# Two-layer transformer trunk with four attention kinds and gated feed-forward

A Trainium2 kernel in Tile, and a series of changes to it. Each change is traced through the code, then its result is given.

The kernel keeps the activations transposed in `x_all` and streams the weights as 1024-column blocks; `run_ahead` issues the DMA of each block after block 0, and ScalarE and VectorE split it into a `hi` and a `lo` half for TensorE. Each pass of a product loop consumes one block and then calls `tick()`, which advances one generator step on each of the queues `evacs`, `background` and `spare`, so PSUM evacuation, attention and the forget gate are written between the matmuls. Early inputs (`x_all`, `con`, `vecs`) are loaded beside the first weight blocks through the `beside` table, except the first pair of `x_all` and the columns of `vecs` below `V_GF`, which are loaded directly at the start. PSUM is split between tag `mm` for the products and tag `at` for the rest and for the up products of `ffn`, with four slots each. Data dependencies between tiles order the engines, and the order of generator steps decides which instruction is written first.

## The inputs

The reference program's inputs, by name, type and shape:

~~~text
x: float32 [1, 256, 2048]
w_in: float32 [2, 2048, 6148]
b_fgate: float32 [2, 4]
w_out: float32 [2, 2048, 2048]
diff_lq1: float32 [2, 64]
diff_lk1: float32 [2, 64]
diff_lq2: float32 [2, 64]
diff_lk2: float32 [2, 64]
diff_subln: float32 [2, 128]
attn_norm: float32 [2, 2048]
w_gate: float32 [2, 2048, 5632]
w_up: float32 [2, 2048, 5632]
w_down: float32 [2, 5632, 2048]
ffn_norm: float32 [2, 2048]
final_norm: float32 [2048]
~~~

## The kernel

This version passes the check below.

~~~python
import math
from collections import deque
from contextlib import ExitStack
import numpy as np
import concourse.bass as bass
import concourse.tile as tile
from concourse import mybir
from concourse._compat import with_exitstack
F32 = mybir.dt.float32
F32R = mybir.dt.float32r
BF16 = mybir.dt.bfloat16
AF = mybir.ActivationFunctionType
ALU = mybir.AluOpType
AX = mybir.AxisListType.X
PSUM = bass.MemoryType.PSUM
P = 128
D = 2048
S = 256
DEPTH = 2
WARM = 12
NH = 4
HD = 128
GW = NH * HD
NJ = D // P
FFN = 5632
NF = FFN // P
NFP = NF // 2
EPS = 1e-6
SUB_EPS = 1e-5
NEG = -3.0e38
ORDER = ("diff", "moba", "fox", "sb")
COL0 = {"fox": 0, "moba": 3 * GW + NH, "diff": 6 * GW + NH, "sb": 9 * GW + NH}
FG0 = 3 * GW
HEAD0 = {"fox": 0, "moba": 4, "diff": 8, "sb": 12}
def pair_columns(name, which, hp):
    c0 = COL0[name] + (0 if which == "q" else GW) + hp * 2 * HD
    base = c0 + np.arange(2 * HD).reshape(2, HD)
    if name == "moba":
        h = base.reshape(2, 2, 64)
        return h.transpose(1, 0, 2).reshape(-1)
    if name == "diff":
        h = base.reshape(2, 2, 2, 32)
        return h.transpose(2, 0, 1, 3).reshape(-1)
    return base.reshape(-1)
C_COS = {"moba": 0, "diff": 512}
C_ID = 1024
C_ONE = C_ID + P
C_U = C_ONE + P
C_TRI = C_U + P
C_SL = C_TRI + P
C_NU = C_SL + P
C_NONE = C_NU + P
C_MQ = C_NONE + P
C_MK = C_MQ + P
C_ALL = C_MK + P
def constants():
    c = np.zeros((P, C_ALL), np.float32)
    pos = np.arange(S, dtype=np.float32)
    for name, dim in (("moba", HD), ("diff", HD // 2)):
        inv = (1.0 / (np.float32(10000.0) ** (np.arange(0, dim, 2, dtype=np.float32) / np.float32(dim)))).astype(np.float32)
        ang = (pos[:, None] * inv[None, :]).astype(np.float32)
        r = P // (dim // 2)
        c[:, C_COS[name]:C_COS[name] + S] = np.tile(np.cos(ang).T, (r, 1))
        c[:, C_COS[name] + S:C_COS[name] + 2 * S] = np.tile(np.sin(ang).T, (r, 1))
    i = np.arange(P)[:, None]
    j = np.arange(P)[None, :]
    for at, m in ((C_ID, i == j), (C_ONE, i == i + 0 * j), (C_U, i > j), (C_TRI, i <= j), (C_SL, i < j)):
        c[:, at:at + P] = m
    c[:, C_NU:C_NU + P] = -1.0 * (i >= j)
    c[:, C_NONE:C_NONE + P] = -1.0
    c[:, C_MQ:C_MQ + P] = np.where(j > i, NEG, 0.0)
    c[:, C_MK:C_MK + P] = np.where(j <= i, NEG, 0.0)
    return c
V_GA, V_GF, V_WF, V_SUB, V_B, V_LAM = 0, 16, 32, 96, 97, 104
V_LAYER = V_LAM + 4 * 64
V_FIN = DEPTH * V_LAYER
V_ALL = V_FIN + 16
def lay_out(inp):
    x_t = np.ascontiguousarray(inp["x"][0].T.reshape(NJ, P, S).transpose(1, 0, 2))
    vec = np.zeros((P, V_ALL), np.float32)
    blocks = np.empty((sum(n for _, _, n in plan()), P, 1024), np.float32)
    at = 0
    def put(w, rows, cols, wide):
        nonlocal at
        m = w[rows][:, cols] if not isinstance(cols, slice) else w[rows, cols]
        k = 1024 // wide
        nb = m.shape[0] // (k * P)
        blocks[at:at + nb] = m.reshape(nb, k, P, wide).transpose(0, 2, 1, 3).reshape(nb, P, 1024)
        at += nb
    every = slice(None)
    for l in range(DEPTH):
        v = vec[:, l * V_LAYER:(l + 1) * V_LAYER]
        v[:, V_GA:V_GA + 16] = inp["attn_norm"][l].reshape(16, P).T
        v[:, V_GF:V_GF + 16] = inp["ffn_norm"][l].reshape(16, P).T
        v[:, V_WF:V_WF + 64] = inp["w_in"][l][:, FG0:FG0 + NH].reshape(16, P, NH).transpose(1, 0, 2).reshape(P, 64)
        v[:, V_SUB] = inp["diff_subln"][l]
        v[:, V_B:V_B + NH] = inp["b_fgate"][l]
        for n, name in enumerate(("diff_lq1", "diff_lk1", "diff_lq2", "diff_lk2")):
            v[:, V_LAM + 64 * n:V_LAM + 64 * (n + 1)] = inp[name][l]
        for kind, what, nb in plan():
            if what[0] != l:
                continue
            if kind == "pair":
                put(inp["w_in"][l], every, pair_columns(*what[1:]), 256)
            elif kind == "v":
                c0 = COL0[what[1]] + 2 * GW
                put(inp["w_in"][l], every, slice(c0, c0 + GW), 512)
            elif kind == "out":
                order = np.concatenate([HEAD0[g] * P + np.arange(GW) for g in ORDER])
                put(inp["w_out"][l], order, np.arange(what[1] * 256, what[1] * 256 + 256), 256)
            elif kind == "ffn":
                c = slice(what[1] * 256, what[1] * 256 + 256)
                for kb in range(4):
                    rows = slice(kb * 512, kb * 512 + 512)
                    put(inp["w_gate"][l], rows, c, 256)
                    put(inp["w_up"][l], rows, c, 256)
            else:
                put(inp["w_down"][l], every, slice(what[1] * 256, what[1] * 256 + 256), 256)
    vec[:, V_FIN:V_FIN + 16] = inp["final_norm"].reshape(16, P).T
    return {"x_t": x_t, "vec": vec, "w": blocks, "consts": constants()}
def plan():
    out = []
    for l in range(DEPTH):
        for g in ORDER:
            pairs = [("pair", (l, g, which, hp), 4) for which in ("q", "k") for hp in range(2)]
            v = [("v", (l, g), 8)]
            out += v + pairs if g == ORDER[0] else pairs + v
        out += [("out", (l, c), 4) for c in range(8)]
        out += [("ffn", (l, c), 8) for c in range(NFP)]
        out += [("down", (l, c), 11) for c in range(8)]
    return out
@with_exitstack
def trunk(ctx: ExitStack, tc: tile.TileContext, x_t, vec, w, consts, y_t):
    nc = tc.nc
    V, A, G, T = nc.vector, nc.scalar, nc.gpsimd, nc.tensor
    cp = ctx.enter_context(tc.tile_pool(name="cp", bufs=1))
    big = ctx.enter_context(tc.tile_pool(name="big", bufs=1))
    wp = ctx.enter_context(tc.tile_pool(name="wp", bufs=3))
    tp = ctx.enter_context(tc.tile_pool(name="tp", bufs=2))
    ps = ctx.enter_context(tc.tile_pool(name="ps", bufs=4, space=PSUM))
    ctx.enter_context(tc.manual_schedule())
    n_blocks = sum(n for _, _, n in plan())
    raws, halves = {}, {}
    RAW, SPLIT = 4, 3
    def load(b):
        raws[b] = wp.tile([P, 1024], F32, name=f"raw{b}", tag="raw", bufs=RAW)
        nc.sync.dma_start(raws[b], w[b])
    def split_parts(b, parts=1):
        raw = raws.pop(b)
        hi = wp.tile([P, 1024], F32R, name=f"hi{b}", tag="hi", bufs=SPLIT)
        lo = wp.tile([P, 1024], F32R, name=f"lo{b}", tag="lo", bufs=SPLIT)
        n = 1024 // parts
        for i in range(parts):
            c = slice(i * n, i * n + n)
            A.activation(hi[:, c], raw[:, c], AF.Copy)
            V.tensor_tensor(lo[:, c], raw[:, c], hi[:, c].bitcast(F32), op=ALU.subtract)
            yield
        halves[b] = (hi, lo)
    def split(b):
        for _ in split_parts(b):
            pass
    vecs = cp.tile([P, V_ALL], F32, name="vecs")
    x_all = big.tile([P, NJ, S], F32, name="x_all")
    xs = [x_all[:, j] for j in range(NJ)]
    con = cp.tile([P, C_ALL], F32, name="con")
    nc.scalar.dma_start(vecs[:, :V_GF], vec[:, :V_GF])
    beside = {b: [(x_all[:, 2 * b:2 * b + 2], x_t[:, 2 * b:2 * b + 2])] for b in range(1, NJ // 2)}
    for b, (to, of, c0, c1) in enumerate([(con, consts, C_ID, C_ALL), (con, consts, 512, C_ID), (con, consts, 0, 512),
                                          (vecs, vec, V_GF, V_ALL)]):
        beside[NJ // 2 + b] = [(to[:, c0:c1], of[:, c0:c1])]
    raws[0] = wp.tile([P, 1024], F32, name="raw0", tag="raw", bufs=RAW)
    for j in range(2):
        nc.sync.dma_start(xs[j], x_t[:, j])
        nc.sync.dma_start(raws[0][:, j * 512:j * 512 + 512], w[0][:, j * 512:j * 512 + 512])
    loaded, done_split = 1, 0
    def run_ahead(b):
        nonlocal loaded, done_split
        while done_split < min(b + SPLIT, n_blocks):
            while loaded < min(done_split + RAW, n_blocks):
                for to, of in beside.get(loaded, ()):
                    nc.sync.dma_start(to, of)
                load(loaded)
                loaded += 1
            if done_split < NJ // 2:
                parts = split_parts(done_split, 1 if done_split else 2)
                for j in range(2 * done_split, 2 * done_split + 2):
                    halves_of_x(j, vcol(0, V_GA + j))
                    next(parts, None)
                for _ in parts:
                    pass
            else:
                split(done_split)
            done_split += 1
    def cst(at, n=P):
        return con[:, at:at + n]
    ident = cst(C_ID)
    id_bf = cp.tile([P, P], BF16, name="id_bf")
    mq_bf = cp.tile([P, P], BF16, name="mq_bf")
    mk_bf = cp.tile([P, P], BF16, name="mk_bf")
    def vcol(l, at, n=1):
        return vecs[:, l * V_LAYER + at:l * V_LAYER + at + n]
    evacs, background, spare = deque(), deque(), deque()
    def step(queue):
        if queue:
            try:
                next(queue[0])
            except StopIteration:
                queue.popleft()
                return step(queue)
    def tick():
        step(evacs)
        step(background)
        step(spare)
    def drain(queue):
        while queue:
            step(queue)
    xh = {}
    state = {}
    def new_norm():
        state["acc"] = tp.tile([P, S], F32, name="acc", tag="acc", bufs=1)
    def square_sum(j):
        if j == 0:
            A.activation(state["acc"], xs[0], AF.Square)
        else:
            sq = tp.tile([P, S], F32, name="sq", tag="sq")
            A.activation(sq, xs[j], AF.Square)
            G.tensor_tensor(state["acc"], state["acc"], sq, op=ALU.add)
    def halves_of_x(j, gain, E=V):
        xh[j] = big.tile([P, 2 * S], F32R, name=f"xh{j}", tag=f"xh{j}")
        A.activation(xh[j][:, :S], xs[j], AF.Copy, scale=gain)
        E.scalar_tensor_tensor(xh[j][:, S:], xs[j], gain, xh[j][:, :S].bitcast(F32), op0=ALU.mult, op1=ALU.subtract)
    def inv_sqrt(out, v, n):
        t = tp.tile([P, 2, 8], F32, name="isq", tag="isq")
        A.activation(t[:, 0, :n], v, AF.Ln)
        A.activation(t[:, 0, :n], t[:, 0, :n], AF.Exp, scale=-0.5)
        V.tensor_tensor(t[:, 1, :n], t[:, 0, :n], t[:, 0, :n], op=ALU.mult)
        V.tensor_tensor(t[:, 1, :n], t[:, 1, :n], v, op=ALU.mult)
        V.tensor_scalar(t[:, 1, :n], t[:, 1, :n], -0.5, 1.5, op0=ALU.mult, op1=ALU.add)
        V.tensor_tensor(out, t[:, 0, :n], t[:, 1, :n], op=ALU.mult)
    def diag_product(cols):
        diag = tp.tile([P, 2, P], F32, name="diag", tag="diag", bufs=1)
        pbc = ps.tile([P, 512], F32, name="pbc", tag="at")
        for t in range(2):
            V.tensor_scalar(diag[:, t], ident, cols[:, t:t + 1], None, op0=ALU.mult)
            T.matmul(pbc[:, t * P:(t + 1) * P], cst(C_ONE), diag[:, t], start=t == 0, stop=t == 1)
        return pbc
    def norm_steps():
        acc = state["acc"]
        pst = ps.tile([P, 512], F32, name="pss", tag="at")
        for t in range(2):
            T.matmul(pst[:, t:t + 1], acc[:, t * P:(t + 1) * P], cst(C_ONE, 1), start=t == 0, stop=t == 1)
        yield
        v = tp.tile([P, 2], F32, name="v", tag="nv")
        V.tensor_scalar(v, pst[:, :2], 1.0 / D, EPS, op0=ALU.mult, op1=ALU.add)
        rcol = tp.tile([P, 2], F32, name="rcol", tag="rcol")
        inv_sqrt(rcol, v, 2)
        yield
        pbc = diag_product(rcol)
        rbc = tp.tile([P, S], F32, name="rbc", tag="rbc", bufs=1)
        A.activation(rbc, pbc[:, :S], AF.Copy)
        state["rcol"], state["rbc"] = rcol, rbc
    def attn_norm_steps(l):
        yield from norm_steps()
        rbc = state["rbc"]
        rope = tp.tile([P, 4, S], F32, name="rope", tag="rope", bufs=1)
        for n in range(4):
            V.tensor_tensor(rope[:, n], con[:, n * S:(n + 1) * S], rbc, op=ALU.mult)
        state["rope"] = {"moba": (rope[:, 0], rope[:, 1]), "diff": (rope[:, 2], rope[:, 3])}
    block = 0
    def pair_product(src):
        nonlocal block
        out = ps.tile([P, 2, S], F32, name="pp", tag="mm")
        for kb in range(4):
            run_ahead(block)
            hi, lo = halves.pop(block)
            for kk in range(4):
                k = kb * 4 + kk
                xk = src[k]
                for c in range(2):
                    at = kk * 256 + c * P
                    T.matmul(out[:, c], hi[:, at:at + P], xk[:, S:], start=k == 0 and c == 0, stop=False)
                    T.matmul(out[:, c], lo[:, at:at + P], xk[:, :S], start=False, stop=False)
                    T.matmul(out[:, c], hi[:, at:at + P], xk[:, :S], start=False, stop=k == NJ - 1 and c == 1)
            block += 1
            tick()
        return out
    def v_product():
        nonlocal block
        outs = [ps.tile([P, GW], F32, name=f"pv{t}", tag="mm") for t in range(2)]
        for kb in range(8):
            run_ahead(block)
            hi, lo = halves.pop(block)
            for kk in range(2):
                k = kb * 2 + kk
                wh, wl = hi[:, kk * GW:(kk + 1) * GW], lo[:, kk * GW:(kk + 1) * GW]
                for t in range(2):
                    xhi, xlo = xh[k][:, t * P:(t + 1) * P], xh[k][:, S + t * P:S + (t + 1) * P]
                    T.matmul(outs[t], xlo, wh, start=k == 0, stop=False)
                    T.matmul(outs[t], xhi, wl, start=False, stop=False)
                    T.matmul(outs[t], xhi, wh, start=False, stop=k == NJ - 1)
            block += 1
            tick()
        return outs
    def product(sources, n_b, tags=("mm",), split_halves=True):
        nonlocal block
        outs = [[ps.tile([P, 2 * S], F32, name=f"po{c}", tag=t) for c in range(2)] for t in tags]
        for kb in range(n_b):
            for n in range(len(tags)):
                run_ahead(block)
                hi, lo = halves.pop(block)
                for kk in range(4):
                    k = kb * 4 + kk
                    xk = sources(k)
                    for c in range(2):
                        at = kk * 256 + c * P
                        end = k == 4 * n_b - 1
                        if split_halves:
                            T.matmul(outs[n][c], hi[:, at:at + P], xk, start=k == 0, stop=False)
                            T.matmul(outs[n][c][:, S:], lo[:, at:at + P], xk[:, :S], start=False, stop=end)
                        else:
                            o = outs[n][c][:, :S]
                            T.matmul(o, hi[:, at:at + P], xk[:, S:], start=k == 0, stop=False)
                            T.matmul(o, lo[:, at:at + P], xk[:, :S], start=False, stop=False)
                            T.matmul(o, hi[:, at:at + P], xk[:, :S], start=False, stop=end)
                block += 1
                tick()
        return outs
    heads = {}
    def tmp(n, shape, name):
        return big.tile(shape, F32, name=name, tag=f"t{n}")
    def rope_pair(name, out, hp, pp):
        cos, sin = state["rope"][name]
        mc = tp.tile([P, 2, S], F32, name="mc", tag="mc", bufs=1)
        ms = tp.tile([P, 2, S], F32, name="ms", tag="ms", bufs=1)
        V.tensor_tensor(mc, pp, cos[:, None, :].to_broadcast([P, 2, S]), op=ALU.mult)
        V.tensor_tensor(ms, pp, sin[:, None, :].to_broadcast([P, 2, S]), op=ALU.mult)
        n = 64 if name == "moba" else 32
        yield
        for i in range(P // n):
            if i * n == 64:
                yield
            r = slice(i * n, (i + 1) * n)
            h = 2 * hp + i * n // 64
            to = 0 if name == "moba" else 64 * (i % 2)
            V.tensor_tensor(out[to:to + n, h], mc[r, 0], ms[r, 1], op=ALU.subtract)
            V.tensor_tensor(out[to + n:to + 2 * n, h], mc[r, 1], ms[r, 0], op=ALU.add)
    def plain_pair(out, hp, pp, scale):
        rbc = state["rbc"][:, None, :].to_broadcast([P, 2, S])
        if scale is None:
            V.tensor_tensor(out[:, 2 * hp:2 * hp + 2], pp, rbc, op=ALU.mult)
        else:
            V.scalar_tensor_tensor(out[:, 2 * hp:2 * hp + 2], pp, scale, rbc, op0=ALU.mult, op1=ALU.mult)
        yield
    def softmax_steps(scores, scale, p0, p1, rs, pair_scale=None):
        s0, s1 = scores
        mx = tp.tile([P, 8], F32, name="mx", tag="mx")
        n = 4 // len(s0)
        for i, s in enumerate(s0):
            V.tensor_reduce(mx[:, n * i:n * i + n], s, axis=AX, op=ALU.max, negate=True)
        for i in range(2):
            V.tensor_reduce(mx[:, 4 + 2 * i:6 + 2 * i], s1[i], axis=AX, op=ALU.max, negate=True)
        if scale != 1.0:
            V.tensor_scalar(mx, mx, scale, None, op0=ALU.mult)
        yield
        sums = tp.tile([P, 8], F32, name="sums", tag="sums")
        for u in range(4):
            A.activation(p0[:, u], s0[u // n][:, u % n], AF.Exp, bias=mx[:, u:u + 1], scale=scale, accum_out=sums[:, u:u + 1])
        yield
        for u in range(4):
            A.activation(p1[:, u], s1[u // 2][:, u % 2], AF.Exp, bias=mx[:, 4 + u:5 + u], scale=scale,
                         accum_out=sums[:, 4 + u:5 + u])
        yield
        V.reciprocal(rs, sums)
    def transpose_steps(p0, p1, units, t0, t1):
        a = ps.tile([P, 2, S], F32, name="pta", tag="at")
        b = ps.tile([P, 2, P], F32, name="ptb", tag="at")
        for i, u in enumerate(units):
            T.transpose(a[:, i, :P], p0[:, u], ident)
            T.transpose(a[:, i, P:], p1[:, u, :P], ident)
            T.transpose(b[:, i], p1[:, u, P:], ident)
        yield
        A.activation(t0, a, AF.Copy)
        V.tensor_copy(t1, b)
        yield
    def new_mixed(name, hp):
        i = HEAD0[name] // 2 + hp
        return big.tile([P, 2, 2 * S], F32R, name=f"mix{i}", tag=f"m{i}")
    def mixed_done(name, hp, t):
        for c in range(2):
            heads[HEAD0[name] + 2 * hp + c] = t[:, c]
    def wait_for(ready):
        while "v" not in ready:
            yield
        return ready["v"]
    def pv_steps(name, t0, t1, ready):
        v = yield from wait_for(ready)
        for hp in range(2):
            o = ps.tile([P, 2, S], F32, name="po", tag="at")
            for i in range(2):
                h = 2 * hp + i
                T.matmul(o[:, i], v[:, 0, h * P:(h + 1) * P], t0[:, h], start=i == 0, stop=False)
                T.matmul(o[:, i, P:], v[:, 1, h * P:(h + 1) * P], t1[:, h], start=False, stop=i == 1)
            m = new_mixed(name, hp)
            yield
            A.activation(m[:, :, :S], o, AF.Copy)
            V.tensor_tensor(m[:, :, S:], o, m[:, :, :S].bitcast(F32), op=ALU.subtract)
            mixed_done(name, hp, m)
            yield
    def gate_steps(l):
        while loaded < 16:
            yield
        acc = big.tile([P, NH, S], F32, name="gacc", tag="m6")
        wf = tp.tile([P, NJ, NH], F32, name="wf", tag="wf", bufs=1)
        V.tensor_tensor(wf, vcol(l, V_WF, 64).rearrange("p (j h) -> p j h", h=NH),
                        vcol(l, V_GA, 16)[:, :, None].to_broadcast([P, NJ, NH]), op=ALU.mult)
        yield
        for j in range(NJ):
            for i in range(2):
                h, g = i, 2 + i
                if j == 0:
                    V.tensor_scalar(acc[:, h], xs[j], wf[:, j, h:h + 1], None, op0=ALU.mult)
                    G.tensor_scalar(acc[:, g], xs[j], wf[:, j, g:g + 1], None, op0=ALU.mult)
                else:
                    V.scalar_tensor_tensor(acc[:, h], xs[j], wf[:, j, h:h + 1], acc[:, h], op0=ALU.mult, op1=ALU.add)
                    t = tp.tile([P, S], F32, name="gt", tag="gt", bufs=1)
                    G.tensor_scalar(t, xs[j], wf[:, j, g:g + 1], None, op0=ALU.mult)
                    G.tensor_tensor(acc[:, g], acc[:, g], t, op=ALU.add)
                yield
        state["gate", l] = acc
    def gate_end_steps(l):
        while ("gate", l) not in state:
            yield
        acc = state["gate", l]
        pf = ps.tile([P, 2, 256], F32, name="pf", tag="at")
        for t in range(2):
            for h in range(NH):
                T.matmul(pf[:, t, h:h + 1], acc[:, h, t * P:(t + 1) * P], cst(C_ONE, 1), start=t == 0 and h == 0,
                         stop=t == 1 and h == NH - 1)
        yield
        f = tp.tile([P, 2, NH], F32, name="f", tag="f", bufs=1)
        e = tp.tile([P, 2, NH], F32, name="e", tag="e", bufs=1)
        for t in range(2):
            V.scalar_tensor_tensor(f[:, t], pf[:, t, :NH], state["rcol"][:, t:t + 1], vcol(l, V_B, NH),
                                   op0=ALU.mult, op1=ALU.add)
        A.activation(e, f, AF.Abs)
        A.activation(e, e, AF.Exp, scale=-1.0)
        A.activation(e, e, AF.Ln, bias=1.0)
        ls = tp.tile([P, 2, NH], F32, name="ls", tag="ls", bufs=1)
        V.scalar_tensor_tensor(ls, f, 0.0, e, op0=ALU.min, op1=ALU.subtract)
        return ls
    def fox_steps(l, q, k, ready):
        ls = yield from gate_end_steps(l)
        p0, p1 = tmp(7, [P, 4, P], "p0"), tmp(6, [P, 4, S], "p1")
        t0, t1 = tmp(10, [P, 4, S], "t0"), tmp(11, [P, 4, P], "t1")
        lm = [tmp(12 if i else 13, [P, 2 - i, NH, P], f"lm{i}") for i in range(2)]
        for h in range(NH):
            V.tensor_scalar(lm[0][:, 0, h], cst(C_ONE), ls[:, 0, h:h + 1], None, op0=ALU.mult)
            for t in range(2):
                V.tensor_scalar((lm[0][:, 1] if t == 0 else lm[1][:, 0])[:, h], cst(C_TRI), ls[:, t, h:h + 1], None,
                                op0=ALU.mult)
        yield
        s0 = ps.tile([P, NH, P], F32, name="s0", tag="at")
        for h in range(NH):
            T.matmul(s0[:, h], q[:, h, :P], k[:, h, :P], start=h == 0, stop=False)
            T.matmul(s0[:, h], lm[0][:, 1, h], cst(C_U), start=False, stop=False)
            T.matmul(s0[:, h], id_bf, mq_bf, start=False, stop=h == NH - 1)
        yield
        s1 = []
        for i in range(2):
            s = ps.tile([P, 2, S], F32, name=f"s1{i}", tag="at")
            for c in range(2):
                h = 2 * i + c
                T.matmul(s[:, c], q[:, h, P:], k[:, h], start=c == 0, stop=False)
                T.matmul(s[:, c, :P], lm[0][:, 0, h], cst(C_U), start=False, stop=False)
                T.matmul(s[:, c], lm[1][:, 0, h], cst(C_ONE, S), start=False, stop=False)
                T.matmul(s[:, c, P:], id_bf, mq_bf, start=False, stop=c == 1)
            s1.append(s)
            yield
        rs = tp.tile([P, 8], F32, name="rs", tag="rs")
        yield from softmax_steps(([s0], s1), 1.0, p0, p1, rs)
        yield from finish_softmax("fox", p0, p1, rs, t0, t1, ready)
    def finish_softmax(name, p0, p1, rs, t0, t1, ready):
        for u in range(4):
            V.tensor_scalar(p0[:, u], p0[:, u], rs[:, u:u + 1], None, op0=ALU.mult)
            V.tensor_scalar(p1[:, u], p1[:, u], rs[:, 4 + u:5 + u], None, op0=ALU.mult)
        yield
        for hp in range(2):
            yield from transpose_steps(p0, p1, (2 * hp, 2 * hp + 1), t0[:, 2 * hp:2 * hp + 2], t1[:, 2 * hp:2 * hp + 2])
        yield from pv_steps(name, t0, t1, ready)
    def moba_steps(l, q, k, ready):
        p0, p1 = tmp(7, [P, 4, P], "p0"), tmp(6, [P, 4, S], "p1")
        t0, t1 = tmp(10, [P, 4, S], "t0"), tmp(11, [P, 4, P], "t1")
        scores = yield from score_steps([(q[:, h], k[:, h]) for h in range(NH)], 1)
        rs = tp.tile([P, 8], F32, name="rs", tag="rs")
        yield from softmax_steps(scores, HD ** -0.5, p0, p1, rs)
        yield from finish_softmax("moba", p0, p1, rs, t0, t1, ready)
    def score_steps(units, banks):
        n = 4 // banks
        s0, s1 = [], []
        for i in range(banks):
            s = ps.tile([P, n, P], F32, name=f"s0{i}", tag="at")
            for c in range(n):
                qu, ku = units[n * i + c]
                T.matmul(s[:, c], qu[:, :P], ku[:, :P], start=c == 0, stop=False)
            for c in range(n):
                T.matmul(s[:, c], id_bf, mq_bf, start=False, stop=c == n - 1)
            s0.append(s)
        yield
        for i in range(2):
            s = ps.tile([P, 2, S], F32, name=f"s1{i}", tag="at")
            for c in range(2):
                qu, ku = units[2 * i + c]
                T.matmul(s[:, c], qu[:, P:], ku, start=c == 0, stop=False)
            for c in range(2):
                T.matmul(s[:, c, P:], id_bf, mq_bf, start=False, stop=c == 1)
            s1.append(s)
        yield
        return s0, s1
    def diff_steps(l, q, k, ready):
        t0, t1 = tmp(10, [P, 4, S], "t0"), tmp(11, [P, 4, P], "t1")
        nlam = state["nlam", l]
        for hp in range(2):
            p0, p1 = tmp(7 + 2 * hp, [P, 4, P], f"p0{hp}"), tmp(6 + 2 * hp, [P, 4, S], f"p1{hp}")
            units = [(q[s * 64:(s + 1) * 64, h], k[s * 64:(s + 1) * 64, h]) for s in range(2) for h in (2 * hp, 2 * hp + 1)]
            scores = yield from score_steps(units, 2)
            rs = tp.tile([P, 8], F32, name="rs", tag="rs")
            yield from softmax_steps(scores, (HD // 2) ** -0.5, p0, p1, rs)
            second = rs.rearrange("p (t s h) -> p t s h", t=2, s=2)[:, :, 1]
            V.tensor_scalar(second, second, nlam, None, op0=ALU.mult)
            for i in range(2):
                for pt, o in ((p0, 0), (p1, 4)):
                    V.tensor_scalar(pt[:, i], pt[:, i], rs[:, o + i:o + i + 1], None, op0=ALU.mult)
                    V.scalar_tensor_tensor(pt[:, i], pt[:, 2 + i], rs[:, o + 2 + i:o + 3 + i], pt[:, i],
                                           op0=ALU.mult, op1=ALU.add)
            yield
            yield from transpose_steps(p0, p1, (0, 1), t0[:, 2 * hp:2 * hp + 2], t1[:, 2 * hp:2 * hp + 2])
        v = yield from wait_for(ready)
        os_ = tmp(12, [P, 2, NH, P], "os")
        sq = tmp(13, [P, 2, NH, P], "osq")
        ss = tp.tile([P, 2, NH], F32, name="ss", tag="ss")
        po = []
        for t in range(2):
            o = ps.tile([P, NH, P], F32, name=f"on{t}", tag="at")
            for h in range(NH):
                vh = [v[:, c, h * P:(h + 1) * P] for c in range(2)]
                T.matmul(o[:, h], t0[:, h, t * P:(t + 1) * P], vh[0], start=h == 0, stop=t == 0 and h == NH - 1)
                if t:
                    T.matmul(o[:, h], t1[:, h], vh[1], start=False, stop=h == NH - 1)
            po.append(o)
        yield
        for t in range(2):
            A.activation(sq[:, t], po[t], AF.Square)
            V.tensor_reduce(ss[:, t], sq[:, t], axis=AX, op=ALU.add)
        yield
        V.tensor_scalar(ss, ss, 1.0 / HD, SUB_EPS, op0=ALU.mult, op1=ALU.add)
        ro = tp.tile([P, 2, NH], F32, name="ro", tag="ro")
        inv_sqrt(ro.rearrange("p t h -> p (t h)"), ss.rearrange("p t h -> p (t h)"), 8)
        yield
        for t in range(2):
            V.tensor_tensor(os_[:, t], po[t], ro[:, t, :, None].to_broadcast([P, NH, P]), op=ALU.mult)
        yield
        gs = state["gsub", l]
        for hp in range(2):
            o = ps.tile([P, 2, S], F32, name="ot", tag="at")
            for i in range(2):
                for t in range(2):
                    T.transpose(o[:, i, t * P:(t + 1) * P], os_[:, t, 2 * hp + i], ident)
            m = new_mixed("diff", hp)
            yield
            A.activation(m[:, :, :S], o, AF.Copy, scale=gs)
            V.scalar_tensor_tensor(m[:, :, S:], o, gs, m[:, :, :S].bitcast(F32), op0=ALU.mult, op1=ALU.subtract)
            mixed_done("diff", hp, m)
            yield
    def sb_steps(l, q, k, ready):
        e0, e1 = tmp(6, [P, 4, S], "e0"), tmp(7, [P, 4, P], "e1")
        n0, n1 = tmp(8, [P, 4, S], "n0"), tmp(9, [P, 4, P], "n1")
        t0, t1 = tmp(10, [P, 4, S], "t0"), tmp(11, [P, 4, P], "t1")
        z0 = []
        for i in range(2):
            z = ps.tile([P, 2, S], F32, name=f"z{i}", tag="at")
            for c in range(2):
                h = 2 * i + c
                T.matmul(z[:, c], k[:, h, :P], q[:, h], start=c == 0, stop=c == 1)
            z0.append(z)
        z1 = ps.tile([P, 4, P], F32, name="z1", tag="at")
        for h in range(NH):
            T.matmul(z1[:, h], k[:, h, P:], q[:, h, P:], start=h == 0, stop=h == NH - 1)
        yield
        for i in range(2):
            A.activation(e0[:, 2 * i:2 * i + 2], z0[i], AF.Abs)
        A.activation(e1, z1, AF.Abs)
        yield
        A.activation(e0, e0, AF.Exp, scale=-1.0)
        A.activation(e1, e1, AF.Exp, scale=-1.0)
        yield
        A.activation(e0, e0, AF.Ln, bias=1.0)
        A.activation(e1, e1, AF.Ln, bias=1.0)
        yield
        for i in range(2):
            V.scalar_tensor_tensor(n0[:, 2 * i:2 * i + 2], z0[i], 0.0, e0[:, 2 * i:2 * i + 2], op0=ALU.max, op1=ALU.add)
        V.scalar_tensor_tensor(n1, z1, 0.0, e1, op0=ALU.max, op1=ALU.add)
        strict = cst(C_SL)[:, None, :].to_broadcast([P, NH, P])
        V.tensor_tensor(n0[:, :, :P], n0[:, :, :P], strict, op=ALU.mult)
        V.tensor_tensor(n1, n1, strict, op=ALU.mult)
        yield
        for i in range(2):
            T.matmul(z0[i], cst(C_NU), n0[:, 2 * i:2 * i + 2], start=False, stop=False, skip_group_check=True)
            T.matmul(z0[i][:, :, P:], cst(C_NONE), n1[:, 2 * i:2 * i + 2], start=False, stop=False, skip_group_check=True)
            for c in range(2):
                T.matmul(z0[i][:, c, :P], id_bf, mk_bf, start=False, stop=c == 1, skip_group_check=True)
        T.matmul(z1, cst(C_NU), n1, start=False, stop=False, skip_group_check=True)
        for h in range(NH):
            T.matmul(z1[:, h], id_bf, mk_bf, start=False, stop=h == NH - 1, skip_group_check=True)
        yield
        for i in range(2):
            A.activation(t0[:, 2 * i:2 * i + 2], z0[i], AF.Exp)
        A.activation(t1, z1, AF.Exp)
        yield
        yield from pv_steps("sb", t0, t1, ready)
    STEPS = {"fox": fox_steps, "moba": moba_steps, "diff": diff_steps, "sb": sb_steps}
    def setup_steps():
        while loaded < 16:
            yield
        V.tensor_copy(id_bf, ident)
        V.tensor_copy(mq_bf, cst(C_MQ))
        V.tensor_copy(mk_bf, cst(C_MK))
        yield
        for l in range(DEPTH):
            init = 0.8 - 0.6 * math.exp(-0.3 * l)
            lv = vcol(l, V_LAM, 256).rearrange("p (a b d) -> p a b d", a=2, b=2)
            pr = tp.tile([P, 2, 64], F32, name="pr", tag="pr", bufs=1)
            V.tensor_tensor(pr, lv[:, :, 0], lv[:, :, 1], op=ALU.mult)
            e = tp.tile([P, 2], F32, name="le", tag="le", bufs=1)
            V.tensor_reduce(e, pr, axis=AX, op=ALU.add)
            A.activation(e, e, AF.Exp)
            nl = cp.tile([P, 1], F32, name=f"nlam{l}")
            V.tensor_tensor(nl, e[:, 1:2], e[:, 0:1], op=ALU.subtract)
            V.tensor_scalar(nl, nl, -init, None, op0=ALU.add)
            state["nlam", l] = nl
            gs = cp.tile([P, 1], F32, name=f"gsub{l}")
            V.tensor_scalar(gs, vcol(l, V_SUB), 1.0 - init, None, op0=ALU.mult)
            state["gsub", l] = gs
            yield
    def first_squares():
        for j in range(NJ):
            square_sum(j)
            if j % 2:
                yield
    def attention(l):
        if l == 0:
            evacs.append(first_squares())
        evacs.append(attn_norm_steps(l))
        for n, name in enumerate(ORDER):
            at = 3 * (n % 2)
            qk = {"q": tmp(at, [P, NH, S], "q"), "k": tmp(at + 1, [P, NH, S], "k")}
            vt = tmp(at + 2, [P, 2, GW], "v")
            ready = {}
            def v_part():
                outs = v_product()
                if n:
                    drain(evacs)
                evacs.append(v_steps(vt, outs, ready))
                if n:
                    drain(evacs)
            def pairs():
                for which in ("q", "k"):
                    for hp in range(2):
                        pp = pair_product(xh)
                        if name in ("moba", "diff"):
                            evacs.append(rope_pair(name, qk[which], hp, pp))
                        else:
                            evacs.append(plain_pair(qk[which], hp, pp, HD ** -0.5 if which == "q" else None))
                evacs.append(mark(ready))
            if n == 0:
                if l == 0:
                    background.append(setup_steps())
                spare.append(gate_steps(l))
                v_part()
                pairs()
                background.append(group_steps(l, name, qk, ready))
            else:
                pairs()
                background.append(group_steps(l, name, qk, ready))
                v_part()
    def v_steps(vt, outs, ready):
        for t in range(2):
            A.activation(vt[:, t], outs[t], AF.Copy, scale=state["rcol"][:, t:t + 1])
        ready["v"] = vt
        yield
    def mark(ready):
        ready["qk"] = True
        yield
    def group_steps(l, name, qk, ready):
        while "qk" not in ready:
            yield
        yield from STEPS[name](l, qk["q"], qk["k"], ready)
    def add_to_x(j, po, gain):
        t = tp.tile([P, S], F32, name="xt", tag="g")
        V.tensor_tensor(t, xs[j], po[:, S:], op=ALU.add)
        V.tensor_tensor(xs[j], t, po[:, :S], op=ALU.add)
        if gain is not None:
            halves_of_x(j, gain)
        square_sum(j)
        if gain is None:
            A.activation(xs[j], xs[j], AF.Copy, scale=vecs[:, V_FIN + j:V_FIN + j + 1])
        yield
    def out_projection(l):
        order = [HEAD0[g] + h for g in ORDER for h in range(NH)]
        new_norm()
        def source(k):
            if order[k] not in heads:
                drain(background)
            return heads[order[k]]
        for c in range(8):
            [po] = product(source, 4)
            for i in range(2):
                j = 2 * c + i
                evacs.append(add_to_x(j, po[i], vcol(l, V_GF + j)))
        heads.clear()
    def ffn(l):
        act = {}
        def act_steps(c, gates, ups):
            rbc = state["rbc"]
            a = big.tile([P, 2, 2 * S], F32R, name=f"act{c}", tag=f"m{c}" if c < 8 else f"t{c - 8}")
            for i in range(2):
                g = tp.tile([P, S], F32, name="g", tag="g")
                u = tp.tile([P, S], F32, name="u", tag="u")
                for src, dst in ((gates[i], g), (ups[i], u)):
                    A.activation(dst, src[:, S:], AF.Copy)
                    V.tensor_tensor(dst, src[:, :S], dst, op=ALU.add)
                    V.tensor_tensor(dst, dst, rbc, op=ALU.mult)
                yield
                A.activation(g, g, AF.Silu)
                V.tensor_tensor(u, u, g, op=ALU.mult)
                A.activation(a[:, i, :S], u, AF.Copy)
                V.tensor_tensor(a[:, i, S:], u, a[:, i, :S].bitcast(F32), op=ALU.subtract)
                act[2 * c + i] = a[:, i]
                yield
        def source(k):
            if k not in act:
                drain(evacs)
            return act[k]
        evacs.append(norm_steps())
        for c in range(NFP):
            gates, ups = product(lambda k: xh[k], 4, ("mm", "at"))
            evacs.append(act_steps(c, gates, ups))
        new_norm()
        last = l + 1 == DEPTH
        for c in range(7 if last else 8):
            if last and c == 6:
                A.activation(tp.tile([P, 1], F32, name="pre", tag="pre", bufs=1), cst(C_ONE, 1), AF.Sqrt)
            [po] = product(source, 11)
            for i in range(2):
                j = 2 * c + i
                evacs.append(add_to_x(j, po[i], None if last else vcol(l + 1, V_GA + j)))
        if last:
            final_norm(product(source, 11, split_halves=False)[0])
    def final_norm(po):
        drain(evacs)
        sums = ps.tile([P, 2], F32, name="sums_ps", tag="at")
        def add(sq, first, last):
            for t in range(2):
                T.matmul(sums[:, t:t + 1], sq[:, t * P:(t + 1) * P], cst(C_ONE, 1), start=first and t == 0,
                         stop=last and t == 1)
        add(state["acc"], True, False)
        for i in range(2):
            j = NJ - 2 + i
            V.tensor_tensor(xs[j], xs[j], po[i][:, :S], op=ALU.add)
            sq = tp.tile([P, S], F32, name="sq", tag="sq")
            A.activation(sq, xs[j], AF.Square)
            add(sq, False, i == 1)
        v = tp.tile([P, 2], F32, name="v", tag="nv")
        V.tensor_scalar(v, sums, 1.0 / D, EPS, op0=ALU.mult, op1=ALU.add)
        r = tp.tile([P, 2, 2], F32, name="rf", tag="rf", bufs=1)
        A.activation(r[:, 0], v, AF.Sqrt)
        for j in range(NJ - 2, NJ):
            A.activation(xs[j], xs[j], AF.Copy, scale=vecs[:, V_FIN + j:V_FIN + j + 1])
        V.reciprocal(r[:, 0], r[:, 0])
        V.tensor_tensor(r[:, 1], r[:, 0], r[:, 0], op=ALU.mult)
        V.scalar_tensor_tensor(r[:, 1], r[:, 1], -0.5, v, op0=ALU.mult, op1=ALU.mult)
        V.scalar_tensor_tensor(r[:, 0], r[:, 1], 1.5, r[:, 0], op0=ALU.add, op1=ALU.mult)
        pbc = diag_product(r[:, 0])
        rbc = tp.tile([P, S], F32, name="rbc", tag="rbc", bufs=1)
        A.activation(rbc, pbc[:, :S], AF.Copy)
        at = 0
        for n in (1, 1, 2, 2, 2, 2, 1, 1):
            for j in range(at, at + n):
                V.tensor_tensor(xs[j], xs[j], pbc[:, :S], op=ALU.mult)
            nc.sync.dma_start(y_t[:, at:at + n], x_all[:, at:at + n])
            at += n
        for j in range(at, NJ, 2):
            for i in range(2):
                G.tensor_tensor(xs[j + i], xs[j + i], rbc, op=ALU.mult)
            nc.scalar.dma_start(y_t[:, j:j + 2], x_all[:, j:j + 2])
    zero = tp.tile([P, 2 * S], BF16, name="zero", tag="g")
    pre = tp.tile([P, 1], F32, name="pre", tag="pre", bufs=1)
    G.memset(pre, 0.0)
    A.activation(pre, pre, AF.Copy)
    V.memset(zero, 0.0)
    pz = ps.tile([P, 2 * S], F32, name="pz", tag="at")
    for n in range(WARM):
        T.matmul(pz, zero[:, :P], zero, start=n == 0, stop=n == WARM - 1)
    new_norm()
    for l in range(DEPTH):
        attention(l)
        out_projection(l)
        ffn(l)
def kernel(**inputs):
    import concourse.bacc as bacc
    from concourse.bass_utils import run_bass_kernel_spmd
    nc = bacc.Bacc("TRN2", target_bir_lowering=False, num_devices=1)
    arrays = lay_out({k: np.asarray(v) for k, v in inputs.items()})
    args = [nc.dram_tensor(n, a.shape, F32, kind="ExternalInput").ap() for n, a in arrays.items()]
    y = nc.dram_tensor("y_t", (P, NJ, S), F32, kind="ExternalOutput").ap()
    with tile.TileContext(nc) as tc:
        trunk(tc, *args, y)
    r = run_bass_kernel_spmd(nc, [arrays], core_ids=[0])
    got = r.results[0]["y_t"]
    return np.ascontiguousarray(got.transpose(1, 0, 2).reshape(D, S).T)[None]
~~~

## The check

Each version is built for the chip and then run in the instruction-level simulator with its race detector on. The run must end, and the outputs must be finite and agree with the reference within bounds. A version can fail by a data race (a PSUM bank conflict among them), a semaphore race, a deadlock, NaN or inf, wrong values, a read of memory that it has not written, or a refusal by the build. The simulator fills memory that was never written with NaN and refuses most reads of bytes that still belong to an earlier tile. Tile gives a tile its slot at its first write; tiles of one tag take their slots in the order in which the code first writes them, while other ready work may be reordered; a deadlock over slots is found when the kernel is built.

## Change 1, to the kernel above

~~~diff
--- before.py
+++ after.py
@@ -415,17 +415,13 @@
                         vcol(l, V_GA, 16)[:, :, None].to_broadcast([P, NJ, NH]), op=ALU.mult)
         yield
         for j in range(NJ):
-            for i in range(2):
-                h, g = i, 2 + i
+            for h in range(NH):
                 if j == 0:
                     V.tensor_scalar(acc[:, h], xs[j], wf[:, j, h:h + 1], None, op0=ALU.mult)
-                    G.tensor_scalar(acc[:, g], xs[j], wf[:, j, g:g + 1], None, op0=ALU.mult)
                 else:
                     V.scalar_tensor_tensor(acc[:, h], xs[j], wf[:, j, h:h + 1], acc[:, h], op0=ALU.mult, op1=ALU.add)
-                    t = tp.tile([P, S], F32, name="gt", tag="gt", bufs=1)
-                    G.tensor_scalar(t, xs[j], wf[:, j, g:g + 1], None, op0=ALU.mult)
-                    G.tensor_tensor(acc[:, g], acc[:, g], t, op=ALU.add)
-                yield
+                if h % 2:
+                    yield
         state["gate", l] = acc
     def gate_end_steps(l):
         while ("gate", l) not in state:
@@ -619,8 +615,6 @@
         yield from pv_steps("sb", t0, t1, ready)
     STEPS = {"fox": fox_steps, "moba": moba_steps, "diff": diff_steps, "sb": sb_steps}
     def setup_steps():
-        while loaded < 16:
-            yield
         V.tensor_copy(id_bf, ident)
         V.tensor_copy(mq_bf, cst(C_MQ))
         V.tensor_copy(mk_bf, cst(C_MK))
~~~

The change accumulates all four forget-gate heads in `gate_steps` on the vector engine, without GpSimd or the `gt` tile, and removes the `loaded < 16` wait from `setup_steps`. Two things are to be checked: whether each column range of `acc` is started at `j == 0` and complete before `state["gate", l]` is set, and whether the DMAs that fill `con` and `vecs` are issued before `setup_steps` reads them.

In the new loop `h` takes all of `range(NH)` for each `j`. At `j == 0` `V.tensor_scalar` writes `acc[:, 0]` to `acc[:, 3]`, and for the 15 later `j` `V.scalar_tensor_tensor` reads and rewrites the same ranges. `state["gate", l] = acc` stands after the loop, so every range is begun and complete by then.

`run_ahead(0)` leaves `loaded` at 6, and each later block adds one. `beside[8]` carries the `con` columns from `C_ID` on, so their DMA is issued with block 8, in `run_ahead(3)`. The first `tick()` follows block 0. It steps `background`, where `setup_steps` now begins at once with `V.tensor_copy(id_bf, ident)`, and `ident` is `cst(C_ID)`.

Nothing written earlier fills those columns, so the copy has no writer to wait for and reads unwritten bytes of `con`. The `V_LAM` columns of `vecs` are read too early as well, on the second tick, since `beside[11]` comes with `run_ahead(6)`; the `con` read precedes it.

Verdict: it reads memory that it has not written, or goes out of bounds.

Result: the version read memory that it had not written, or went out of bounds.

~~~text
RuntimeError: Attempt to read data for sbuf tensor con_74 (id: 8) accessed memory that's uninitialized
~~~

## Change 2, to the kernel above

~~~diff
--- before.py
+++ after.py
@@ -415,17 +415,13 @@
                         vcol(l, V_GA, 16)[:, :, None].to_broadcast([P, NJ, NH]), op=ALU.mult)
         yield
         for j in range(NJ):
-            for i in range(2):
-                h, g = i, 2 + i
+            for h in range(NH):
                 if j == 0:
                     V.tensor_scalar(acc[:, h], xs[j], wf[:, j, h:h + 1], None, op0=ALU.mult)
-                    G.tensor_scalar(acc[:, g], xs[j], wf[:, j, g:g + 1], None, op0=ALU.mult)
                 else:
                     V.scalar_tensor_tensor(acc[:, h], xs[j], wf[:, j, h:h + 1], acc[:, h], op0=ALU.mult, op1=ALU.add)
-                    t = tp.tile([P, S], F32, name="gt", tag="gt", bufs=1)
-                    G.tensor_scalar(t, xs[j], wf[:, j, g:g + 1], None, op0=ALU.mult)
-                    G.tensor_tensor(acc[:, g], acc[:, g], t, op=ALU.add)
-                yield
+                if h % 2:
+                    yield
         state["gate", l] = acc
     def gate_end_steps(l):
         while ("gate", l) not in state:
~~~

The change moves the two forget-gate heads that GpSimd accumulated in `gate_steps` to the vector engine and drops the `gt` tile, keeping two yields per `j`. Two things are to be checked: whether every head's range of `acc` is written at `j == 0` before it is accumulated into, and whether `gacc` is finished and read before `mix6` takes the slot of tag `m6`.

For each `j` the loop now visits `h` 0 to 3. At `j == 0` `V.tensor_scalar` writes each `acc[:, h]` from `xs[0]`; from `j == 1` on `V.scalar_tensor_tensor` takes that range as its addend and writes it back element for element. The yields after `h` 1 and 3 only cut this sequence; they do not change its order. Each range therefore has a first write before any accumulation. The remaining wait for `loaded < 16` puts all reads after `beside[7]`, which ends `x_all`, and `beside[11]`, which ends `vecs`.

`gacc` has the one slot of tag `m6`. Its last readers are the `pf` matmuls in `gate_end_steps`, called at the head of `fox_steps`. `mix6` is made by `new_mixed("sb", 0)`, since `HEAD0["sb"] // 2` is 6. `background` is first in, first out and takes `fox` before `sb`.

The accumulation takes one step for `wf` and 32 for the heads, so in layer 0 it runs from tick 11 to tick 43, while `fox_steps` is queued after tick 64. `gacc` is finished, read and released before `mix6` is written.

Verdict: it passes the check.

Result: the version passed the check.

## Change 3, on top of change 2

~~~diff
--- before.py
+++ after.py
@@ -789,13 +789,11 @@
                 G.tensor_tensor(xs[j + i], xs[j + i], rbc, op=ALU.mult)
             nc.scalar.dma_start(y_t[:, j:j + 2], x_all[:, j:j + 2])
     zero = tp.tile([P, 2 * S], BF16, name="zero", tag="g")
-    pre = tp.tile([P, 1], F32, name="pre", tag="pre", bufs=1)
-    G.memset(pre, 0.0)
-    A.activation(pre, pre, AF.Copy)
-    V.memset(zero, 0.0)
+    G.memset(zero, 0.0)
     pz = ps.tile([P, 2 * S], F32, name="pz", tag="at")
     for n in range(WARM):
         T.matmul(pz, zero[:, :P], zero, start=n == 0, stop=n == WARM - 1)
+    A.activation(zero[:, :1], zero[:, :1], AF.Copy)
     new_norm()
     for l in range(DEPTH):
         attention(l)
~~~

The change removes the start-up `pre` tile, clears `zero` on GpSimd, and moves the early ScalarE copy after the warm-up matmuls, in place on `zero[:, :1]`. Two things are to be checked: whether the in-place write to `zero` is ordered after the memset and every matmul that reads it, and whether the slot of `zero` under tag `g` is released before later tiles of that tag need it.

`G.memset(zero, 0.0)` writes the whole tile, and 12 warm-up matmuls read it as `zero[:, :P]` and as `zero`. Both operands contain column 0. The ScalarE copy is written after the loop and both reads and writes that column. Its read depends on the memset, and its write must follow every matmul that reads the same bytes; these tracked dependencies supply the waits between GpSimd, TensorE and ScalarE. The matmuls wait only for the memset, so no circle forms, and no line reads `zero` afterwards.

Tag `g` of pool `tp` has two slots. `zero` takes 512 bf16 columns, 1024 bytes, the same as the `[P, S]` F32 tiles `xt` and `g`. All accessors of `zero` are the memset, the matmuls and the copy, all at the start, so its slot is released before the first `xt` appears in `out_projection(0)`.

The removed `pre` leaves nothing unwritten. The later `pre` in `ffn` is a tile of its own, written by `AF.Sqrt` from `cst(C_ONE, 1)`, and `pz` is never read.

Verdict: it passes the check.

Result: the version passed the check.

## Change 4, on top of change 2

~~~diff
--- before.py
+++ after.py
@@ -422,11 +422,8 @@
                     V.scalar_tensor_tensor(acc[:, h], xs[j], wf[:, j, h:h + 1], acc[:, h], op0=ALU.mult, op1=ALU.add)
                 if h % 2:
                     yield
-        state["gate", l] = acc
-    def gate_end_steps(l):
-        while ("gate", l) not in state:
-            yield
-        acc = state["gate", l]
+        yield
+        yield
         pf = ps.tile([P, 2, 256], F32, name="pf", tag="at")
         for t in range(2):
             for h in range(NH):
@@ -443,9 +440,12 @@
         A.activation(e, e, AF.Ln, bias=1.0)
         ls = tp.tile([P, 2, NH], F32, name="ls", tag="ls", bufs=1)
         V.scalar_tensor_tensor(ls, f, 0.0, e, op0=ALU.min, op1=ALU.subtract)
-        return ls
+        state["ls", l] = ls
+        yield
     def fox_steps(l, q, k, ready):
-        ls = yield from gate_end_steps(l)
+        while ("ls", l) not in state:
+            yield
+        ls = state["ls", l]
         p0, p1 = tmp(7, [P, 4, P], "p0"), tmp(6, [P, 4, S], "p1")
         t0, t1 = tmp(10, [P, 4, S], "t0"), tmp(11, [P, 4, P], "t1")
         lm = [tmp(12 if i else 13, [P, 2 - i, NH, P], f"lm{i}") for i in range(2)]
@@ -615,8 +615,6 @@
         yield from pv_steps("sb", t0, t1, ready)
     STEPS = {"fox": fox_steps, "moba": moba_steps, "diff": diff_steps, "sb": sb_steps}
     def setup_steps():
-        while loaded < 16:
-            yield
         V.tensor_copy(id_bf, ident)
         V.tensor_copy(mq_bf, cst(C_MQ))
         V.tensor_copy(mk_bf, cst(C_MK))
~~~

The change folds `gate_end_steps` into `gate_steps`, hands `ls` to `fox_steps` through `state["ls", l]`, and removes the `loaded < 16` wait from `setup_steps`. Two things are to be checked: whether the `spare` queue sets `state["ls", l]` before any `drain(background)` depends on it, and whether the loads of `con` and `vecs` precede their reads in `setup_steps`.

`gate_steps` takes one `spare` step per tick: one for `wf`, 32 for the heads, two bare yields, `pf` on step 36, `ls` on step 37. `fox_steps` is queued after tick 64 and `drain(background)` follows tick 96, so the written hand-over is early enough. `setup_steps` now reads `con` on tick 1, before `beside[8]` is issued in `run_ahead(3)`. That fault needs a run; the build comes first.

It stops on tag `at`, four slots. In layer 1 `loaded < 16` is false at once, so `pf` falls on tick 36. `diff_steps` starts on tick 27, and its second pass writes two `s0` tiles on tick 35 and two `s1` tiles on tick 36, just before `pf`.

Their last readers are the `AF.Exp` activations of ticks 38 and 39. On tick 37 ScalarE receives `A.activation(e, f, AF.Abs)`; `f` reads `pf`. The Trainium skill's page on PSUM calls ScalarE's queue strict FIFO. `tc.manual_schedule()` keeps ScalarE's instructions in the written order here, so `Exp` waits behind `Abs`; `Abs` needs `pf`, and `pf` needs a slot that only `Exp` frees. Weight matmuls behind `pf` stall, and the `raw` loads with them.

Verdict: it deadlocks.

Result: the version deadlocked.

~~~text
DeadlockException: Deadlock detected!
Tile pf_12135 (needed by I-12136, InstMatmult from kernel.py::430) is waiting for a slot of tag 'at' of pool 'ps' (bufs=4); all of that tag's slots are held by s00_12085, s01_12090, s10_12125, s11_12130.
Tile raw435_12232 (needed by I-12233, InstDMACopy from kernel.py::147) is waiting for a slot of tag 'raw' of pool 'wp' (bufs=4); all of that tag's slots are held by raw431_12051, raw432_12095, raw433_12145, raw434_12195.
If the tiles on a line above must be live at the same time, raise bufs= for their tag or give some of them another tag.
  line 809, in kernel: with tile.TileContext(nc) as tc:
~~~

## Change 5, on top of change 2

~~~diff
--- before.py
+++ after.py
@@ -407,8 +407,6 @@
             mixed_done(name, hp, m)
             yield
     def gate_steps(l):
-        while loaded < 16:
-            yield
         acc = big.tile([P, NH, S], F32, name="gacc", tag="m6")
         wf = tp.tile([P, NJ, NH], F32, name="wf", tag="wf", bufs=1)
         V.tensor_tensor(wf, vcol(l, V_WF, 64).rearrange("p (j h) -> p j h", h=NH),
@@ -422,11 +420,8 @@
                     V.scalar_tensor_tensor(acc[:, h], xs[j], wf[:, j, h:h + 1], acc[:, h], op0=ALU.mult, op1=ALU.add)
                 if h % 2:
                     yield
-        state["gate", l] = acc
-    def gate_end_steps(l):
-        while ("gate", l) not in state:
-            yield
-        acc = state["gate", l]
+        yield
+        yield
         pf = ps.tile([P, 2, 256], F32, name="pf", tag="at")
         for t in range(2):
             for h in range(NH):
@@ -443,9 +438,12 @@
         A.activation(e, e, AF.Ln, bias=1.0)
         ls = tp.tile([P, 2, NH], F32, name="ls", tag="ls", bufs=1)
         V.scalar_tensor_tensor(ls, f, 0.0, e, op0=ALU.min, op1=ALU.subtract)
-        return ls
+        state["ls", l] = ls
+        yield
     def fox_steps(l, q, k, ready):
-        ls = yield from gate_end_steps(l)
+        while ("ls", l) not in state:
+            yield
+        ls = state["ls", l]
         p0, p1 = tmp(7, [P, 4, P], "p0"), tmp(6, [P, 4, S], "p1")
         t0, t1 = tmp(10, [P, 4, S], "t0"), tmp(11, [P, 4, P], "t1")
         lm = [tmp(12 if i else 13, [P, 2 - i, NH, P], f"lm{i}") for i in range(2)]
~~~

The change folds `gate_end_steps` into `gate_steps`, passes `ls` through `state["ls", l]`, and removes the `loaded < 16` wait at the head of `gate_steps`. Two things are to be checked: whether the `vecs` columns and `xs[j]` that `gate_steps` reads have their DMAs issued before those reads, and whether `state["rcol"]` belongs to the current layer when `f` is computed.

`run_ahead(0)` leaves `loaded` at 6, and tick 1 now computes `wf` from columns 32 to 95 of `vecs`, whose DMA, `beside[11]`, is issued in `run_ahead(6)`. That is a read before the write. `xs[j]` is safe: it is first used on tick 2j + 2, and all of `x_all` is queued by `run_ahead(2)`. The `vecs` fault appears only on a run, after the build.

`attn_norm_steps` sets `state["rcol"]` on tick 11 in layer 0 and on tick 5 in layer 1; `f` is written on tick 37, so the layer is right.

The build fails on tag `at`, with four slots. One step for `wf`, 32 for the heads and two yields put `pf` on tick 36 of layer 0. `diff_steps`, started on tick 27, has just filled all slots: two `s0` on tick 35, two `s1` on tick 36. Their `AF.Exp` readers come on ticks 38 and 39. `AF.Abs` of `f` is queued on tick 37, ahead of them in ScalarE's strict FIFO (the Trainium skill, PSUM page). `Exp` waits for `Abs`, `Abs` for `pf`, `pf` for `Exp`.

Verdict: it deadlocks.

Result: the version deadlocked.

~~~text
DeadlockException: Deadlock detected!
Tile pf_1489 (needed by I-1490, InstMatmult from kernel.py::428) is waiting for a slot of tag 'at' of pool 'ps' (bufs=4); all of that tag's slots are held by s00_1439, s01_1444, s10_1479, s11_1484.
Tile raw43_1586 (needed by I-1587, InstDMACopy from kernel.py::147) is waiting for a slot of tag 'raw' of pool 'wp' (bufs=4); all of that tag's slots are held by raw39_1405, raw40_1449, raw41_1499, raw42_1549.
If the tiles on a line above must be live at the same time, raise bufs= for their tag or give some of them another tag.
  line 809, in kernel: with tile.TileContext(nc) as tc:
~~~
